# A change to a kernel

A Trainium2 kernel in Tile for eight cores. Each change is traced through the code before it is run; then its result is given, and at the end why.

## The inputs

From the reference program:

~~~python
D_MODEL = 1024
BATCH = 1
SEQ = 256
DEPTH = 1
N_MIXERS = 2
ATTN_HEADS = 8
HEAD_DIM = D_MODEL // ATTN_HEADS
MOBA_BLOCK = 256
MOBA_TOPK = 3
Q_CHUNK = 16
CONV_WIDTH = 3
FFN_HIDDEN = ((-(-8 * D_MODEL // 3) + 255) // 256) * 256
RMS_EPS = 1e-6
N_ATTN_LAYERS = (DEPTH + N_MIXERS - 1) // N_MIXERS
N_CONV_LAYERS = DEPTH // N_MIXERS
kernel_name = "moba_shortconv_hybrid_trunk"
_drawn_inputs = setup_float32
def setup_float32(seed: int = 0) -> dict:
    key = jax.random.key(0)
    ks = jax.random.split(key, 12)
    D, F = D_MODEL, FFN_HIDDEN
    na, nc = N_ATTN_LAYERS, N_CONV_LAYERS
    f32 = jnp.float32
    def w(k, shape, fan_in):
        return jax.random.normal(k, shape, f32) * (fan_in ** -0.5)
    def gain(k, shape):
        return 1.0 + 0.05 * jax.random.normal(k, shape, f32)
    return {
        "x": jax.random.normal(ks[0], (BATCH, SEQ, D), f32),
        "attn_norm": gain(ks[1], (na, D)),
        "attn_w_qkv": w(ks[2], (na, D, 3 * ATTN_HEADS * HEAD_DIM), D),
        "attn_w_o": w(ks[3], (na, ATTN_HEADS * HEAD_DIM, D), ATTN_HEADS * HEAD_DIM),
        "conv_norm": gain(ks[4], (nc, D)),
        "conv_w_in": w(ks[5], (nc, D, 3 * D), D),
        "conv_w": w(ks[6], (nc, CONV_WIDTH, D), CONV_WIDTH),
        "conv_w_out": w(ks[7], (nc, D, D), D),
        "ffn_norm": gain(ks[8], (DEPTH, D)),
        "ffn_w_in": w(ks[9], (DEPTH, D, 2 * F), D),
        "ffn_w_out": w(ks[10], (DEPTH, F, D), F),
        "final_norm": gain(ks[11], (D,)),
    }
def setup_float32(seed=0):
    import zlib
    import numpy as np
    out = dict(_drawn_inputs(seed))
    spreads = {}
    factors = {'attn_norm': 2.971, 'ffn_norm': 3.823}
    for name, (base, spread) in spreads.items():
        noise = np.random.default_rng([zlib.crc32(name.encode()), seed]).standard_normal(out[name].shape)
        drawn = base * np.exp(spread * noise) if base else spread * noise
        out[name] = __import__('jax').numpy.asarray(drawn.astype(out[name].dtype))
    for name, factor in factors.items():
        out[name] = (out[name] * factor).astype(out[name].dtype)
    return out
def setup_inputs():
    return {k: jnp.asarray(v).astype(jnp.bfloat16) for k, v in setup_float32(0).items()}
~~~

## The kernel

This version passes the check below.

~~~python
import concourse.bass as bass
import concourse.tile as tile
from concourse import mybir
BF = mybir.dt.bfloat16
F32 = mybir.dt.float32
R32 = mybir.dt.float32r
AF = mybir.ActivationFunctionType
OP = mybir.AluOpType
AX = mybir.AxisListType
ET = mybir.EngineType
D = 1024
S = 256
NT = 2
FC = 352
FJ = ((slice(0, 256, 2), 128), (slice(1, 256, 2), 128), (slice(256, 352), 96))
SPLIT = "R (a b) f -> S (R a) b f"
EPS = 1e-6
SCALE = 128 ** -0.5
RS = SCALE ** 0.5
NEG = -1e30
MESH = ("core_a", "core_b", "hbm")
def input_shard_spec():
    return {
        "attn_w_o": (None, None, MESH),
        "ffn_w_out": (None, None, MESH),
        "ffn_norm": (None, MESH),
        "final_norm": (MESH,),
    }
def kernel(tc, ins, outs):
    nc = tc.nc
    x = ins["x"]
    out = outs[0]
    pid = nc.sync.partition_id()
    pidT = nc.tensor.partition_id()
    def after(inst, other):
        tc.add_manual_dep(inst.ins, other.ins.name,
                          mybir.DependencyInfo(mybir.DependencyClass.Sync, mybir.DependencyReason.DATA), reason="pace")
    with (
        tc.sbuf_pool(name="w", bufs=1) as wp,
        tc.sbuf_pool(name="tmp", bufs=2) as tp,
        tc.psum_pool(name="ps", bufs=7) as pp,
        tc.psum_pool(name="pw", bufs=1) as pw,
        tc.manual_schedule(engines={ET.PE, ET.DVE, ET.Activation, ET.Pool, ET.SP}),
    ):
        def acc_tile():
            return pp.tile([128, 512], F32, name="acc")
        def tps_tile():
            return pp.tile([128, 8, 128], BF, name="tps", tag="acc")
        xs = [wp.tile([128, D], BF, name=f"x{h}") for h in range(NT)]
        gn = wp.tile([8, 128], BF, name="gn")
        gn2 = wp.tile([1, 128], BF, name="gn2")
        gf1 = wp.tile([1, 128], BF, name="gf1")
        nc.scalar.dma_start(out=xs[0][:], in_=x[0, 0:128, :])
        nc.scalar.dma_start(out=gn[:], in_=ins["attn_norm"][0, :].rearrange("(k p) -> k p", p=128))
        wq = [[wp.tile([128, 4, 128], BF, name=f"wq{t}{c}") for c in range(2)] for t in range(3)]
        wqv = ins["attn_w_qkv"][0, :, :].rearrange("(k p) c -> p k c", p=128)
        for t, c in ((0, 0), (1, 0), (0, 1), (1, 1), (2, 0), (2, 1)):
            if t == 2 and c == 0:
                nc.sync.dma_start(out=gn2[:], in_=ins["ffn_norm"][0:1, :])
                nc.sync.dma_start(out=gf1[:], in_=ins["final_norm"][:].unsqueeze(0))
                nc.sync.dma_start(out=xs[1][:], in_=x[0, 128:256, :])
            nc.sync.dma_start(out=wq[t][c][:], in_=wqv[:, c * 4:c * 4 + 4, bass.ds(pid * 128 + t * D, 128)])
        wo = wp.tile([128, 8, 128], BF, name="wo")
        nc.sync.dma_start(out=wo[:], in_=ins["attn_w_o"][0, :, :].rearrange("(p k) c -> p k c", k=8))
        wi = [wp.tile([128, 2, 2, FC], BF, name=f"wi{c}") for c in range(4)]
        wiv = ins["ffn_w_in"][0, :, :].rearrange("(k p) c -> p k c", p=128)
        def load_wi(c, t, dep=None):
            d = nc.sync.dma_start(out=wi[c][:, :, t, :], in_=wiv[:, c * 2:c * 2 + 2, bass.ds(pid * FC + t * 2816, FC)])
            if dep is not None:
                after(d, dep)
        load_wi(0, 0)
        load_wi(0, 1)
        gfin = wp.tile([128, 128], BF, name="gfin")
        wx = wp.tile([128, 8, 2, 128], BF, name="wx")
        wx2 = wp.tile([96, 8, 128], BF, name="wx2")
        wxv = ins["ffn_w_out"][0, :, :].rearrange("(r f) c -> f r c", r=8)
        def load_wx(a, b, dep):
            after(nc.sync.dma_start(out=wx[:, a:b, :, :].rearrange("p r i c -> p r (i c)"),
                                    in_=wxv[0:256, a:b, :].rearrange("(p i) r c -> p r i c", i=2)), dep)
        def load_wx2(dep):
            for r in range(8):
                after(nc.sync.dma_start(out=wx2[r * 12:r * 12 + 12, :, :],
                                        in_=wxv[256:352, r, :].rearrange("(a b) c -> a b c", b=8)), dep)
        zer = wp.tile([128, 512], BF, name="zer")
        nc.vector.memset(zer[:], 0.0)
        ones = wp.tile([128, 128], BF, name="ones")
        nc.vector.memset(ones[:], 1.0)
        nhalf = wp.tile([128, 2], F32, name="nhalf")
        nc.vector.memset(nhalf[:], -0.5)
        epst = wp.tile([128, 1], F32, name="epst")
        nc.vector.memset(epst[:], EPS)
        eps8 = wp.tile([128, 1], F32, name="eps8")
        nc.vector.memset(eps8[:], EPS * D / 8)
        warm = wp.tile([128, 1], F32, name="warm")
        nc.scalar.activation(warm[:], epst[:], AF.Exp)
        ident = wp.tile([128, 128], BF, name="ident")
        nc.gpsimd.memset(ident[:], 1.0)
        nc.gpsimd.affine_select(out=ident[:], in_=ident[:], pattern=[[-1, 128]], compare_op=OP.is_equal, fill=0.0,
                                base=0, channel_multiplier=1)
        mask = wp.tile([128, 128], BF, name="mask")
        nc.gpsimd.memset(mask[:], 0.0)
        nc.gpsimd.affine_select(out=mask[:], in_=mask[:], pattern=[[-1, 128]], compare_op=OP.is_ge, fill=NEG,
                                base=0, channel_multiplier=1)
        identf = wp.tile([128, 128], F32, name="identf")
        nc.gpsimd.tensor_copy(identf[:], ident[:])
        wps = pw.tile([128, 512], F32, name="wps")
        def spin(n, cols=512):
            for _ in range(n):
                nc.tensor.matmul(wps[:, 0:cols], zer[:, 0:128], zer[:, 0:cols], start=True, stop=True)
        nc.tensor.matmul(wps[:, 0:128], zer[:, 0:128], zer[:, bass.ds(pidT * 16, 128)], start=True, stop=True)
        spin(2)
        spin(1, 256)
        g9 = wp.tile([128, 9], F32, name="g9")
        xTa = [wp.tile([128, 4, 128], BF, name=f"xTa{h}") for h in range(NT)]
        xTb = [wp.tile([128, 2, 128], BF, name=f"xTb{h}") for h in range(NT)]
        xTc = [wp.tile([128, 2, 128], BF, name=f"xTc{h}") for h in range(NT)]
        def xk(k, h):
            return xTa[h][:, k, :] if k < 4 else xTb[h][:, k - 4, :] if k < 6 else xTc[h][:, k - 6, :]
        gps = pp.tile([128, 1024], BF, name="gps", tag="acc")
        nc.tensor.transpose(gps[:, 0:8], gn[:], ident[0:8, 0:8])
        nc.vector.tensor_copy(g9[:, 0:8], gps[:, 0:8])
        txs = [None] * NT
        rs = [wp.tile([128, 1], F32, name=f"rs{h}") for h in range(NT)]
        r = [wp.tile([128, 1], F32, name=f"r{h}") for h in range(NT)]
        rb = [wp.tile([128, 128], F32, name=f"rb{h}") for h in range(NT)]
        qk, va, sps = [None] * NT, [None] * NT, [None] * NT
        qs = [wp.tile([128, 2, 128], F32, name=f"qs{h}") for h in range(NT)]
        v = wp.tile([128, NT, 128], BF, name="v")
        def xpose(h):
            txs[h] = tps_tile(), tps_tile(), tps_tile()
            for k in range(8):
                t, o = (0, k) if k < 4 else (1, k - 4) if k < 6 else (2, k - 6)
                nc.tensor.transpose(txs[h][t][:, o, :], xs[h][:, k * 128:(k + 1) * 128], ident[:])
        def evac(h, a, n):
            dst, t = (xTa[h], txs[h][0]) if a == 0 else (xTb[h], txs[h][1])
            nc.vector.tensor_tensor(dst[:], t[:, 0:n, :], g9[:, a:a + n].unsqueeze(2).to_broadcast([128, n, 128]), OP.mult)
        def evac2(h):
            for k in range(2):
                nc.scalar.activation(xTc[h][:, k, :], txs[h][2][:, k, :], AF.Copy, scale=g9[:, 6 + k:7 + k])
        def square(h):
            ss = wp.tile([128, 1], F32, name=f"ss{h}")
            junk = tp.tile([128, D], BF, name="junk")
            n = 640 if h else D
            nc.scalar.activation(junk[:, 0:n], xs[h][:, 0:n], AF.Square, accum_out=ss[:])
            var = wp.tile([128, 1], F32, name=f"var{h}")
            if h:
                sq = wp.tile([128, 1], F32, name="sq2")
                nc.vector.scalar_tensor_tensor(junk[:, n:D], xs[h][:, n:D], 1.0 / (D * SCALE), xs[h][:, n:D], OP.mult,
                                               OP.mult, accum_out=sq[:])
            nc.gpsimd.tensor_scalar(var[:], ss[:], 1.0 / (D * SCALE), EPS / SCALE, OP.mult, OP.add)
            if h:
                nc.gpsimd.tensor_tensor(var[:], var[:], sq[:], OP.add)
            nc.gpsimd.tensor_tensor(rs[h][:], var[:], nhalf[:, 0:1], OP.pow)
            nc.gpsimd.tensor_scalar(r[h][:], rs[h][:], 1.0 / RS, None, OP.mult)
        def bc(dst, col):
            nc.tensor.matmul(dst, col.bitcast(R32).to_broadcast([128, 128]), identf[:].bitcast(R32), start=True, stop=True)
        def rbc(h):
            rps = acc_tile()
            bc(rps[:, 0:128], rs[h][:])
            (nc.scalar.copy if h else nc.vector.tensor_copy)(rb[h][:], rps[:, 0:128])
        def proj(c, h):
            if c == 0:
                qk[h] = acc_tile()
            for t in range(2):
                for k in range(4):
                    nc.tensor.matmul(qk[h][:, t * 128:(t + 1) * 128], wq[t][c][:, k, :], xk(c * 4 + k, h),
                                     start=t + c + k == 0, stop=t * 8 + c * 4 + k == 15)
        def qkscale(h):
            nc.vector.tensor_tensor(qs[h][:], qk[h][:, 0:256].rearrange("p (t n) -> p t n", t=2),
                                    rb[h][:].unsqueeze(1).to_broadcast([128, 2, 128]), OP.mult)
        def vproj(c, h):
            if c == 0:
                va[h] = acc_tile()
            for k in range(4):
                nc.tensor.matmul(va[h][:, 0:128], xk(c * 4 + k, h), wq[2][c][:, k, :], start=c + k == 0, stop=c * 4 + k == 7)
        def vscale(h):
            if h:
                nc.vector.tensor_scalar(v[:, h, :], va[h][:, 0:128], r[h][:], None, OP.mult)
            else:
                nc.scalar.activation(v[:, h, :], va[h][:, 0:128], AF.Copy, scale=r[h][:])
        def scores(h):
            sps[h] = acc_tile()
            hs = slice(h * 128, (h + 1) * 128)
            nc.tensor.matmul(sps[h][:, hs], ident[:], mask[:], start=True, stop=False)
            nc.tensor.matmul(sps[h][:, hs], qs[h][:, 0, :].bitcast(R32), qs[h][:, 1, :].bitcast(R32), start=False, stop=True)
            if h:
                nc.tensor.matmul(sps[h][:, 0:128], qs[1][:, 0, :].bitcast(R32), qs[0][:, 1, :].bitcast(R32), start=True, stop=True)
        p = [wp.tile([128, (h + 1) * 128], BF, name=f"p{h}") for h in range(NT)]
        pT = [wp.tile([128, h + 1, 128], BF, name=f"pT{h}") for h in range(NT)]
        rsm = [wp.tile([128, 1], F32, name=f"rsm{h}") for h in range(NT)]
        nmx = [wp.tile([128, 1], F32, name=f"nmx{h}") for h in range(NT)]
        sm = [wp.tile([128, 1], F32, name=f"sm{h}") for h in range(NT)]
        dn = [wp.tile([128, 128], F32, name=f"dn{h}") for h in range(NT)]
        at = [wp.tile([128, 128], BF, name=f"at{h}") for h in range(NT)]
        def rowmax(h):
            nc.vector.tensor_reduce(nmx[h][:], sps[h][:, 0:(h + 1) * 128], axis=AX.X, op=OP.max, negate=True)
        def softmax(h):
            nc.scalar.activation(p[h][:], sps[h][:, 0:(h + 1) * 128], AF.Exp, bias=nmx[h][:], accum_out=sm[h][:])
        tpp = [None] * NT
        def pTr(h):
            tpp[h] = tps_tile()
            for j in range(h + 1):
                nc.tensor.transpose(tpp[h][:, j, :], p[h][:, j * 128:(j + 1) * 128], ident[:])
        def den(h):
            dps = acc_tile()
            bc(dps[:, 0:128], rsm[h][:])
            nc.scalar.copy(dn[h][:], dps[:, 0:128])
        def pv(h):
            acc = acc_tile()
            for j in range(h + 1):
                nc.tensor.matmul(acc[:, 0:128], v[:, j, :], pT[h][:, j, :], start=j == 0, stop=j == h)
            return nc.vector.tensor_tensor(at[h][:], acc[:, 0:128], dn[h][:, 0:128], OP.mult)
        atA = [wp.tile([128, 8, 128], BF, name=f"atA{h}") for h in range(NT)]
        x1A = [wp.tile([128, 8, 128], BF, name=f"x1A{h}") for h in range(NT)]
        stA = [wp.tile([128, 8, 1], F32, name=f"stA{h}") for h in range(NT)]
        acA = [[wp.tile([n, 8, 128], BF, name=f"acA{h}{j}") for j, (_, n) in enumerate(FJ)] for h in range(NT)]
        fsA = [wp.tile([128, 9, 1], F32, name=f"fsA{h}") for h in range(NT)]
        fiA = [wp.tile([128, 8, 128], BF, name=f"fiA{h}") for h in range(NT)]
        shared = [t[:] for t in (*atA, *x1A, *stA, *acA[0], *acA[1], *fiA)] + [t[:, 0:8, :] for t in fsA]
        with tc.collective(replica_groups=[list(range(8))], shared_outs=shared, sems=22) as cc:
            sems = list(cc.sems)
            def bcast(dst, src, repeat="R p f -> S p R f"):
                sem = sems.pop()
                inc = cc.remote_dma_broadcast_einops(dst, src, remote_sem=sem, repeat=repeat,
                                                      sizes={"b": 8} if repeat == SPLIT else None)
                cc.wait_inc(sem, inc, acquire=[dst])
                return cc.last_trigger
            xpose(0)
            spin(1)
            evac(0, 0, 4)
            evac(0, 4, 2)
            square(0)
            evac2(0)
            proj(0, 0)
            rbc(0)
            proj(1, 0)
            spin(1)
            qkscale(0)
            scores(0)
            xpose(1)
            square(1)
            rowmax(0)
            tps = tps_tile()
            nc.tensor.transpose(tps[:, 2, 0:1], gn2[:], ident[0:1, 0:1])
            softmax(0)
            evac2(1)
            evac(1, 0, 4)
            vproj(0, 0)
            pTr(0)
            nc.vector.reciprocal(rsm[0][:], sm[0][:])
            evac(1, 4, 2)
            nc.vector.tensor_copy(pT[0][:], tpp[0][:, 0:1, :])
            vproj(1, 0)
            vscale(0)
            nc.vector.tensor_copy(g9[:, 8:9], tps[:, 2, 0:1])
            den(0)
            proj(0, 1)
            last = pv(0)
            for c in (slice(0, 64), slice(64, 128)):
                bcast(atA[0][:, :, c], at[0][:, c], SPLIT)
            for c, t in ((1, 0), (1, 1)):
                load_wi(c, t, last)
            rbc(1)
            proj(1, 1)
            qkscale(1)
            vproj(0, 1)
            vproj(1, 1)
            scores(1)
            rowmax(1)
            x1f = [wp.tile([128, 128], F32, name=f"x1f{h}") for h in range(NT)]
            xg = [wp.tile([128, 128], BF, name=f"xg{h}") for h in range(NT)]
            sqs = [wp.tile([128, 128], BF, name=f"sq{h}") for h in range(NT)]
            HALF = (slice(0, 64), slice(64, 128))
            def oproj_x(h):
                accs = [acc_tile() for _ in HALF]
                for acc, c in zip(accs, HALF):
                    nc.tensor.matmul(acc[:, 0:64], xs[h][:, bass.ds(pidT * 128, 128)], ident[:, c], start=True, stop=False)
                return accs
            def oproj(h, accs):
                for acc, c in zip(accs, HALF):
                    for k in range(8):
                        nc.tensor.matmul(acc[:, 0:64], wo[:, k, :], atA[h][:, k, c], start=False, stop=k == 7)
                    last = nc.vector.tensor_scalar(xg[h][:, c], acc[:, 0:64], g9[:, 8:9], None, OP.mult)
                    bcast(x1A[h][:, :, c], xg[h][:, c])
                return last
            def osq(h, accs):
                n = 128 // len(accs)
                for i, acc in enumerate(accs):
                    nc.scalar.activation(sqs[h][:, i * n:i * n + n], acc[:, 0:n], AF.Square)
            def x1copy(h, accs):
                n = 128 // len(accs)
                for i, acc in enumerate(accs):
                    nc.scalar.activation(x1f[h][:, i * n:i * n + n], acc[:, 0:n], AF.Copy)
            def sumsq(h):
                sacc = acc_tile()
                nc.tensor.matmul(sacc[:, 0:1], sqs[h][:], ones[:, 0:1], start=True, stop=True)
                st = wp.tile([128, 1], F32, name=f"st{h}")
                last = nc.scalar.activation(st[:], sacc[:, 0:1], AF.Identity, bias=eps8[:])
                bcast(stA[h][:], st[:])
                return last
            acc0 = oproj_x(0)
            last = oproj(0, acc0)
            load_wi(2, 0, last)
            load_wi(2, 1, last)
            softmax(1)
            spin(1)
            gps = acc_tile()
            nc.tensor.matmul(gps[:, 0:128], ones[0:1, :], gf1[:], start=True, stop=True)
            osq(0, acc0)
            x1copy(0, acc0)
            pTr(1)
            nc.scalar.copy(pT[1][:], tpp[1][:, 0:2, :])
            nc.vector.reciprocal(rsm[1][:], sm[1][:])
            vscale(1)
            nc.vector.tensor_copy(gfin[:], gps[:, 0:128])
            den(1)
            acc1 = oproj_x(1)
            last = pv(1)
            for c in HALF:
                bcast(atA[1][:, :, c], at[1][:, c], SPLIT)
            sumsq(0)
            load_wi(3, 0, last)
            load_wi(3, 1, last)
            rr = [wp.tile([128, 128], F32, name=f"rr{h}") for h in range(NT)]
            hr = [wp.tile([128, 1], F32, name=f"hr{h}") for h in range(NT)]
            ir = [wp.tile([128, 1], F32, name=f"ir{h}") for h in range(NT)]
            s2s = []
            x1s = [wp.tile([128, 128], BF, name=f"x1s{h}") for h in range(NT)]
            def ffn_norm(h):
                s2 = wp.tile([128, 1], F32, name=f"s2{h}")
                nc.vector.reduce_sum(s2[:], stA[h][:, :, 0], axis=AX.X)
                s2s.append(s2)
            def ffn_norm3(h):
                nc.gpsimd.tensor_tensor(hr[h][:], s2s[h][:], nhalf[:, 0:1], OP.pow)
                nc.gpsimd.tensor_tensor(ir[h][:], s2s[h][:], hr[h][:], OP.mult)
                nc.gpsimd.tensor_scalar(ir[h][:], ir[h][:], D ** -0.5, None, OP.mult)
                nc.gpsimd.tensor_scalar(fsA[h][:, 8, :], s2s[h][:], EPS, None, OP.mult)
            def ffn_norm2(h):
                rps = acc_tile()
                bc(rps[:, 0:128], hr[h][:])
                nc.scalar.activation(rr[h][:], rps[:, 0:128], AF.Copy, scale=0.5 * D ** 0.5)
            x1t = [None] * NT
            def resid(h):
                x1t[h] = acc_tile()
                nc.tensor.matmul(x1t[h][:, 0:128], x1f[h][:].bitcast(R32), identf[:].bitcast(R32), start=True, stop=True)
            def resid2(h):
                nc.scalar.activation(x1s[h][:], x1t[h][:, 0:128], AF.Copy, scale=ir[h][:])
            def up(gu, h, j, k):
                sl, n = FJ[j]
                for t in range(2):
                    nc.tensor.matmul(gu[0:n, t * 128:(t + 1) * 128], wi[k // 2][:, k % 2, t, sl], x1A[h][:, k, :],
                                     start=t + k == 0, stop=t + k == 8)
            def glu(gu, h, j):
                n = FJ[j][1]
                gs = tp.tile([128, 128], F32, name="gs")
                nc.vector.tensor_tensor(gs[:n], gu[:n, 0:128], rr[h][:n], OP.mult)
                t = tp.tile([128, 128], F32, name="t")
                nc.scalar.activation(t[:n], gs[:n], AF.Tanh)
                yield
                m = tp.tile([128, 128], F32, name="m")
                nc.vector.tensor_tensor(m[:n], gs[:n], gu[:n, 128:256], OP.mult)
                yield
                b = wp.tile([n, 128], BF, name=f"b{h}{j}")
                last = nc.vector.scalar_tensor_tensor(b[:], t[:n], 1.0, m[:n], OP.add, OP.mult)
                bcast(acA[h][j][:], b[:], SPLIT) if j == 2 else bcast(acA[h][j][:], b[:])
                yield
            gus = [acc_tile() for _ in FJ]
            resid(0)
            for k in range(4):
                for j in range(3):
                    up(gus[j], 0, j, k)
            ffn_norm(0)
            last = oproj(1, acc1)
            ffn_norm3(0)
            load_wx(0, 4, last)
            load_wx(4, 6, last)
            load_wx(6, 8, last)
            load_wx2(last)
            osq(1, acc1)
            x1copy(1, acc1)
            for j in range(3):
                for k in range(4, 6):
                    up(gus[j], 0, j, k)
            sumsq(1)
            resid(1)
            ffn_norm2(0)
            gl = [glu(gus[j], 0, j) for j in range(3)]
            for k in range(6, 8):
                up(gus[0], 0, 0, k)
            next(gl[0])
            for k in range(6, 8):
                up(gus[1], 0, 1, k)
            next(gl[0])
            next(gl[1])
            next(gl[0])
            ffn_norm(1)
            resid2(0)
            for k in range(6, 8):
                up(gus[2], 0, 2, k)
            next(gl[1])
            next(gl[1])
            next(gl[2])
            next(gl[2])
            next(gl[2])
            ffn_norm3(1)
            for j in range(3):
                gu = acc_tile()
                for k in range(8):
                    up(gu, 1, j, k)
                    if (j, k) == (1, 0):
                        ffn_norm2(1)
                        list(glu(gus[0], 1, 0))
                        resid2(1)
                if j == 0:
                    gus = [gu]
                else:
                    list(glu(gu, 1, j))
            s3 = [wp.tile([128, 1], F32, name=f"s3{h}") for h in range(NT)]
            r3 = [wp.tile([128, 1], F32, name=f"r3{h}") for h in range(NT)]
            fs = [wp.tile([128, 1], F32, name=f"fs{h}") for h in range(NT)]
            fi = [wp.tile([128, 128], BF, name=f"fi{h}") for h in range(NT)]
            facc = []
            for h in range(NT):
                acc = acc_tile()
                facc.append(acc)
                for j in range(3):
                    for rr_ in range(8):
                        nc.tensor.matmul(acc[:, 0:128], acA[h][j][:, rr_, :], wx[:, rr_, j, :] if j < 2 else wx2[:, rr_, :],
                                         start=j + rr_ == 0, stop=j == 2 and rr_ == 7)
                    if j == 0:
                        nc.tensor.matmul(acc[:, 0:128], ident[:], x1s[h][:], start=False, stop=False)
            def fin_send(h):
                junk2 = tp.tile([128, 128], BF, name="junk2")
                nc.scalar.activation(junk2[:], facc[h][:, 0:128], AF.Square, accum_out=fs[h][:])
                bcast(fsA[h][:, 0:8, :], fs[h][:])
            def fin_send2(h):
                nc.vector.scalar_tensor_tensor(fi[h][:], facc[h][:, 0:128], D ** 0.5, gfin[:], OP.mult, OP.mult)
                bcast(fiA[h][:], fi[h][:])
            def fin_norm(h):
                nc.vector.reduce_sum(s3[h][:], fsA[h][:, :, 0], axis=AX.X)
                nc.gpsimd.tensor_tensor(r3[h][:], s3[h][:], nhalf[:, 0:1], OP.pow)
            def fin_out(h):
                o = wp.tile([128, 8, 128], BF, name=f"o{h}")
                for c in range(2):
                    cs = slice(c * 4, c * 4 + 4)
                    nc.vector.tensor_scalar(o[:, cs, :], fiA[h][:, cs, :], r3[h][:], None, OP.mult)
                    nc.sync.dma_start(out=out[0, h * 128:(h + 1) * 128, c * 512:c * 512 + 512],
                                      in_=o[:, cs, :].rearrange("p r c -> p (r c)"))
            fin_send(0)
            fin_send2(0)
            fin_norm(0)
            fin_send(1)
            fin_send2(1)
            fin_out(0)
            fin_norm(1)
            fin_out(1)
~~~

## The check

Each version is built for the chip and then run in the instruction-level simulator with its race detector on. The run must end, and the outputs must be finite and agree with the reference within bounds. A version can fail by a data race, a semaphore race, a deadlock, NaN or inf, wrong values, a read of memory that it has not written, or a refusal by the build. The simulator fills memory that was never written with NaN and refuses most reads of bytes that still belong to an earlier tile. Tile gives a tile its slot at its first write; tiles of one tag take their slots in the order in which the code first writes them, while other ready work may be reordered; a deadlock over slots is found when the kernel is built.

## Change 1, to the kernel above

~~~diff
--- before.py
+++ after.py
@@ -70,6 +70,8 @@
                 after(d, dep)
         load_wi(0, 0)
         load_wi(0, 1)
+        load_wi(1, 0)
+        load_wi(1, 1)
         gfin = wp.tile([128, 128], BF, name="gfin")
         wx = wp.tile([128, 8, 2, 128], BF, name="wx")
         wx2 = wp.tile([96, 8, 128], BF, name="wx2")
@@ -78,9 +80,8 @@
             after(nc.sync.dma_start(out=wx[:, a:b, :, :].rearrange("p r i c -> p r (i c)"),
                                     in_=wxv[0:256, a:b, :].rearrange("(p i) r c -> p r i c", i=2)), dep)
         def load_wx2(dep):
-            for r in range(8):
-                after(nc.sync.dma_start(out=wx2[r * 12:r * 12 + 12, :, :],
-                                        in_=wxv[256:352, r, :].rearrange("(a b) c -> a b c", b=8)), dep)
+            after(nc.sync.dma_start(out=wx2[:].rearrange("(r a) b c -> r a (b c)", a=12),
+                                    in_=wxv[256:352, :, :].rearrange("(a b) r c -> r a b c", b=8)), dep)
         zer = wp.tile([128, 512], BF, name="zer")
         nc.vector.memset(zer[:], 0.0)
         ones = wp.tile([128, 128], BF, name="ones")
@@ -258,8 +259,8 @@
             last = pv(0)
             for c in (slice(0, 64), slice(64, 128)):
                 bcast(atA[0][:, :, c], at[0][:, c], SPLIT)
-            for c, t in ((1, 0), (1, 1)):
-                load_wi(c, t, last)
+            for t in range(2):
+                load_wi(2, t, last)
             rbc(1)
             proj(1, 1)
             qkscale(1)
@@ -300,8 +301,8 @@
                 return last
             acc0 = oproj_x(0)
             last = oproj(0, acc0)
-            load_wi(2, 0, last)
-            load_wi(2, 1, last)
+            load_wi(3, 0, last)
+            load_wi(3, 1, last)
             softmax(1)
             spin(1)
             gps = acc_tile()
@@ -315,12 +316,12 @@
             nc.vector.tensor_copy(gfin[:], gps[:, 0:128])
             den(1)
             acc1 = oproj_x(1)
+            sumsq(0)
             last = pv(1)
             for c in HALF:
                 bcast(atA[1][:, :, c], at[1][:, c], SPLIT)
-            sumsq(0)
-            load_wi(3, 0, last)
-            load_wi(3, 1, last)
+            load_wx(0, 4, last)
+            load_wx(4, 6, last)
             rr = [wp.tile([128, 128], F32, name=f"rr{h}") for h in range(NT)]
             hr = [wp.tile([128, 1], F32, name=f"hr{h}") for h in range(NT)]
             ir = [wp.tile([128, 1], F32, name=f"ir{h}") for h in range(NT)]
@@ -330,8 +331,8 @@
                 s2 = wp.tile([128, 1], F32, name=f"s2{h}")
                 nc.vector.reduce_sum(s2[:], stA[h][:, :, 0], axis=AX.X)
                 s2s.append(s2)
+                nc.gpsimd.tensor_tensor(hr[h][:], s2[:], nhalf[:, 0:1], OP.pow)
             def ffn_norm3(h):
-                nc.gpsimd.tensor_tensor(hr[h][:], s2s[h][:], nhalf[:, 0:1], OP.pow)
                 nc.gpsimd.tensor_tensor(ir[h][:], s2s[h][:], hr[h][:], OP.mult)
                 nc.gpsimd.tensor_scalar(ir[h][:], ir[h][:], D ** -0.5, None, OP.mult)
                 nc.gpsimd.tensor_scalar(fsA[h][:, 8, :], s2s[h][:], EPS, None, OP.mult)
@@ -366,40 +367,35 @@
                 yield
             gus = [acc_tile() for _ in FJ]
             resid(0)
+            ffn_norm(0)
+            ffn_norm3(0)
             for k in range(4):
                 for j in range(3):
                     up(gus[j], 0, j, k)
-            ffn_norm(0)
             last = oproj(1, acc1)
-            ffn_norm3(0)
-            load_wx(0, 4, last)
-            load_wx(4, 6, last)
             load_wx(6, 8, last)
             load_wx2(last)
+            ffn_norm2(0)
             osq(1, acc1)
+            gl = [glu(gus[j], 0, j) for j in range(3)]
+            for k in range(4, 8):
+                up(gus[0], 0, 0, k)
+            sumsq(1)
+            next(gl[0])
             x1copy(1, acc1)
-            for j in range(3):
-                for k in range(4, 6):
-                    up(gus[j], 0, j, k)
-            sumsq(1)
+            for k in range(4, 8):
+                up(gus[1], 0, 1, k)
             resid(1)
-            ffn_norm2(0)
-            gl = [glu(gus[j], 0, j) for j in range(3)]
-            for k in range(6, 8):
-                up(gus[0], 0, 0, k)
-            next(gl[0])
-            for k in range(6, 8):
-                up(gus[1], 0, 1, k)
             next(gl[0])
             next(gl[1])
             next(gl[0])
+            resid2(0)
             ffn_norm(1)
-            resid2(0)
-            for k in range(6, 8):
+            for k in range(4, 8):
                 up(gus[2], 0, 2, k)
             next(gl[1])
+            next(gl[2])
             next(gl[1])
-            next(gl[2])
             next(gl[2])
             next(gl[2])
             ffn_norm3(1)
~~~

### Trace

1. The hunks, in order.
   a. `load_wi(1, 0)` and `load_wi(1, 1)` move to the start, with no dependency.
   b. `load_wx2`: eight DMAs become one, with destination `wx2[:].rearrange("(r a) b c -> r a (b c)", a=12)`.
   c. After `pv(0)`, `wi[2]` is loaded in place of `wi[1]`.
   d. After `oproj(0)`, `wi[3]` is loaded in place of `wi[2]`.
   e. `sumsq(0)` goes ahead of `pv(1)`; `load_wx(0, 4)` and `load_wx(4, 6)` now follow `pv(1)`.
   f. The `pow` into `hr[h]` moves from `ffn_norm3` into `ffn_norm`.
   g. `ffn_norm(0)` and `ffn_norm3(0)` go ahead of the first `up` calls. `ffn_norm2(0)` goes ahead of `osq(1)`, and `x1copy(1)` comes after the first `next(gl[0])`. The k = 4..7 loops are regrouped, as are the `gl` steps. The tags touched are `acc` (7 slots), `gs`, `t` and `m` (2 each).

2. Weight coverage (a, c, d). The reader is `wi[k // 2][:, k % 2, t, sl]`. The calls are now (0,0), (0,1), (1,0), (1,1), then (2,t) with `last = pv(0)`, then (3,t) with `last` from `oproj(0)`. All four tiles and both t are each loaded once. No dependency comes from later code: `pv(0)` and `oproj(0)` precede every `up`. `wx` chunks 0:4, 4:6 and 6:8 are each loaded once, before the final matmuls. Closed by the list of calls.

3. Index map of `load_wx2`. Before, `wx2[r*12+a, b, c]` took `wxv[256+8a+b, r, c]`. After, destination index (r, a, b·128+c) is partition 12r+a, and source `"(a b) r c -> r a b c"` with b = 8 gives row 256+8a+b of chunk r. First: r=0, a=0 gives partition 0, rows 256..263. Middle: r=4, a=5 gives partition 53, rows 296..303. Last: r=7, a=11 gives partition 95, rows 344..351. Both sides hold 8·12·1024 elements. The source has one dimension more than the destination, as the printed `load_wx` has too ([128,4,256] against [128,4,2,128]), so the dimension counts need not match. The logical map is the same.

4. Is that destination legal? Its dimensions are r (step 12 partitions, count 8), a (step 1 partition, count 12) and 1024 elements. The Trainium skill's DMA page warns that a non-leading SBUF dimension stepping whole partitions builds and runs but mis-addresses, because the partition comes from dim 0 only. Taken literally, a is such a dimension, and 11 of every 12 rows would go astray. Against that, r steps exactly 12 times a's step, so (r a) is a uniform run of 96 partitions. It folds to `[96][1024]`, which is the plain tile. The warning's example `(k p) f -> p k f` swaps the two and cannot fold. Nothing printed shows whether the fold is made. This stays a real risk, and the deciding lines are not here.

5. `sumsq(0)` before `pv(1)`. It reads `sqs[0]`, written by `osq(0)`, which is earlier on ScalarE. ScalarE order is `osq(0)`, `x1copy(0)`, the `pT[1]` copy, the `dn[1]` copy, then `st0`. PE order is den, `oproj_x(1)`, `sacc`, then the pv matmuls. `sacc` needs a slot; of the earlier tiles, `va1`, `acc0`, `gps`, `tpp1` and `dps` have all their readers earlier in code: `vscale(1)`, `x1copy(0)`, the `gfin` copy, the `pT[1]` copy, the `dn` copy. None waits on `sacc` or on `pv(1)`. The returned `last` is still the one from `pv(1)`. No cycle.

6. Semaphores. Pops: atA 4, x1A 4, stA 2, acA 6, fsA 2, fiA 2, which makes 20 of 22. Each broadcast still has its own semaphore; `st0` and the two `atA[1]` halves only swap which ones they pop. Every core runs the same order, so the pairing agrees across cores.

7. `hr` producer. `ffn_norm(h)` writes `s2` on VectorE, then `hr[h]` on GpSimd. The readers are `ffn_norm3` (`ir`) and `ffn_norm2` (`bc`). For h=0 all three run in that order; for h=1, `ffn_norm(1)` comes before `ffn_norm3(1)` and `ffn_norm2(1)`. The operands are [128,1] fp32 in SBUF, as before. Written before read in both trips.

8. Does `ffn_norm(0)` ahead of `oproj(1)` block across cores? VectorE waits there for `stA[0]` from all cores. Each core sends it in `sumsq(0)`, which needs `oproj(0)` and hence `atA[0]`. The `atA[1]` sends also precede the wait in code. Nothing the wait needs lies after it. Likewise `ffn_norm(1)` waits for `stA[1]`, sent in `sumsq(1)`, which follows `osq(1)` and `oproj(1)`; none needs the `m` or `b` steps that come after the wait. Even if the `hr` pow holds GpSimd, the sends it needs are earlier in the program.

9. PSUM slots in the regrouped part, the tightest place. Order of first writes: `acc1` (2 tiles), `sacc0`, pv, `x1t[0]`, three `gus`, then `rps` of `ffn_norm2(0)`, `sacc1`, `x1t[1]`. At `rps`, the live tiles are `acc1` ×2 (read until `x1copy(1)`), `x1t[0]` and `gus` ×3, which is 6. One of 7 slots is free, since `sacc0` and the pv tile are finished. A strict ring would hand `rps` the second `acc1` slot, and `x1copy(1)` sits behind the `rr` activation on ScalarE, a cycle. Tile, however, allocates from a pool of free slots, so `rps` takes the free one.

10. Next, `sacc1`. With 6 live plus `rps`, it needs `rps` released. Its reader, the `rr` activation, precedes `osq(1)` on ScalarE, and `sacc1` needs `sqs[1]` from `osq(1)` anyway. So it is released by then. `x1t[1]` needs `x1f[1]`, written by `x1copy(1)`, which also ends `acc1`'s use; three slots are then available. The h=1 `gu` tiles come after `resid2(0)` and the `gl` reads. Exactly 7 at the peak, and it closes.

11. ScalarE against PE there: `rr`, `osq(1)`, `st1`, tanh of `gl[0]`, `x1copy(1)`. The tanh needs `gs`, hence `gus[0]` with k = 4..7, which PE issues before `sumsq(1)`. `st1` needs `sacc1`, issued before the `gus[1]` loops. `resid(1)` comes after those loops and needs only `x1copy(1)`. No loop.

12. Accumulation flags. Each `gus[j]` lies in its own tile; start only at t+k=0 and stop at t=1, k=7. k still runs 0..3 then 4..7 for each j, so the regrouping leaves each group whole.

13. Rotating tiles. `gs2` takes the slot of `gs0`, last read by `m0`; `t2` takes that of `t0`, last read by `b0`; `m2` that of `m0`, read by `b0`. The steps run gl0 three times, then gl1 m, gl2 tanh, gl1 b, gl2 m, gl2 b. Every release precedes its reuse. Each generator gets exactly three `next` calls, so all three `acA[0]` broadcasts are issued.

14. Weighing. The orderings, semaphores and slots close. The riskiest new access is the single `wx2` DMA, with partitions over r and a; it is held up by step 3's map and by (r a) being 96 uniform partitions. If it is not folded, `wx2` would be left mostly unwritten or the operand refused. The forecast is a pass, with that reservation.

Verdict before the run: it passes the check (chance of passing: 64 in 100).

### Result

The version read memory that it had not written, or went out of bounds.

~~~text
concourse.bass_interp.WorkerFailure: Worker process crashed during simulation: 1 (exit code 1), 2 (exit code 1), 3 (exit code 1), 4 (exit code 1), 5 (exit code 1), 6 (exit code 1), 7 (exit code 1), 8 (exit code 1)
Worker 1 raised ValueError: wx2_146: access pattern [[12288, 8], [1, 12288]] at element offset 0, with 2-byte elements, spans bytes [0, 24576) of each partition, counted from the tensor's first byte there, but the tensor's bytes there are [0, 2048). On trn2 a run past the end does not wrap into the next partition: it lands on whatever is allocated after the tensor in the same one. Keep the access inside the tensor, or allocate one tensor that covers the whole range
(The other workers' errors are in this exception's `raised`, and on stderr.)
~~~

## Trying a fix

Step 4 found it. In `[[12288, 8], [1, 12288]]`, 12288 = 12·1024: only r remains in dim 0, while a joins the elements, giving 24576 bytes against `wx2`'s 2048. As a cure, each r therefore gets its own DMA over 12 partitions, a in dim 0.

~~~diff
--- before.py
+++ after.py
@@ -81,6 +81,7 @@
                                     in_=wxv[0:256, a:b, :].rearrange("(p i) r c -> p r i c", i=2)), dep)
         def load_wx2(dep):
-            after(nc.sync.dma_start(out=wx2[:].rearrange("(r a) b c -> r a (b c)", a=12),
-                                    in_=wxv[256:352, :, :].rearrange("(a b) r c -> r a b c", b=8)), dep)
+            for r in range(8):
+                after(nc.sync.dma_start(out=wx2[r * 12:r * 12 + 12, :, :],
+                                        in_=wxv[256:352, r, :].rearrange("(a b) c -> a b c", b=8)), dep)
         zer = wp.tile([128, 512], BF, name="zer")
         nc.vector.memset(zer[:], 0.0)
~~~

Each DMA now has a in dim 0 and 1024 elements per partition, 2048 bytes, and the eight slices cover partitions 0 to 95 once. These are the lines of the passing kernel. No tile or collective semaphore is added; the only cost is seven more DMAs. What remains is a fault hidden by the crash, above all in the cross-core waits, which recount without a cycle. A pass is likely. Chance of passing: 88 in 100.

The patched version was refused by the build.

~~~text
[INTERNAL_ERROR] [NCC_INLA001] Unhandled exception with message: === BIR verification failed ===
Reason: Instruction output is consumed by FP32r matmult I-259 but is not rounded to FP32r
Instruction: I-168
Opcode: TensorCopy
Instruction Source: (TensorCopy: I-168)Source Kernel "test_kernel:timed_kernel"File "kernel.py",line 107
~~~

### A second try, on top of the first

The build names another fault, and the out-of-bounds `wx2` access, which the simulator reported, has not been run again. Line 107 is `nc.gpsimd.tensor_copy(identf[:], ident[:])`, the TensorCopy I-168. It writes `identf` as F32, while I-259 reads it as FP32r through `.bitcast(R32)`; a bitcast relabels bytes and rounds nothing. No changed line touches either side, so why the first kernel passed is not shown. `rs`, `rsm`, `hr`, `qs` and `x1f` carry the same slip: an F32 write, then an R32 read in `bc`, `scores` or `resid`. Here an R32 read needs an R32 write: either six kinds of producer on three engines write R32, or four matmuls read F32. The readers are chosen, because no engine's rounding then matters and the stored values are used as written.

~~~diff
--- before.py
+++ after.py
@@ -156,5 +156,5 @@
             nc.gpsimd.tensor_scalar(r[h][:], rs[h][:], 1.0 / RS, None, OP.mult)
         def bc(dst, col):
-            nc.tensor.matmul(dst, col.bitcast(R32).to_broadcast([128, 128]), identf[:].bitcast(R32), start=True, stop=True)
+            nc.tensor.matmul(dst, col.to_broadcast([128, 128]), identf[:], start=True, stop=True)
         def rbc(h):
             rps = acc_tile()
@@ -185,7 +185,7 @@
             hs = slice(h * 128, (h + 1) * 128)
             nc.tensor.matmul(sps[h][:, hs], ident[:], mask[:], start=True, stop=False)
-            nc.tensor.matmul(sps[h][:, hs], qs[h][:, 0, :].bitcast(R32), qs[h][:, 1, :].bitcast(R32), start=False, stop=True)
+            nc.tensor.matmul(sps[h][:, hs], qs[h][:, 0, :], qs[h][:, 1, :], start=False, stop=True)
             if h:
-                nc.tensor.matmul(sps[h][:, 0:128], qs[1][:, 0, :].bitcast(R32), qs[0][:, 1, :].bitcast(R32), start=True, stop=True)
+                nc.tensor.matmul(sps[h][:, 0:128], qs[1][:, 0, :], qs[0][:, 1, :], start=True, stop=True)
         p = [wp.tile([128, (h + 1) * 128], BF, name=f"p{h}") for h in range(NT)]
         pT = [wp.tile([128, h + 1, 128], BF, name=f"pT{h}") for h in range(NT)]
@@ -345,5 +345,5 @@
             def resid(h):
                 x1t[h] = acc_tile()
-                nc.tensor.matmul(x1t[h][:, 0:128], x1f[h][:].bitcast(R32), identf[:].bitcast(R32), start=True, stop=True)
+                nc.tensor.matmul(x1t[h][:, 0:128], x1f[h][:], identf[:], start=True, stop=True)
             def resid2(h):
                 nc.scalar.activation(x1s[h][:], x1t[h][:, 0:128], AF.Copy, scale=ir[h][:])
~~~

No FP32r matmul is left, so no operand needs rounding. In all four matmuls both operands are F32, and shapes, tiles, semaphores and start flags stay as they were. The values can only come closer to the reference. The new risks are a build rule for plain F32 matmuls, above all for the broadcast stationary operand, and a further refusal that this one hid. Both are small beside the cure. Chance of passing: 82 in 100.

The patched version passed the check.

The pass confirms both patches together: in-bounds `wx2` loads and a build without FP32r matmuls (not run on a chip). They cure what was reported, giving up the single `wx2` DMA and FP32r in four matmul lines. "No changed line touches either side" is too wide: the matmul lines and the `identf` copy are unchanged, but the call `ffn_norm2(0)`, which reads `identf`, and the `pow` that writes `hr[h]` were moved. Which matmul I-259 is, is not printed. "can only come closer to the reference" is unproven. Writing R32 in the producers was the alternative.

## Why change 1 failed

The rule is in the Trainium skill's DMA page: an SBUF operand's partitions come from dim 0 alone. The loop slice `wx2[r * 12:r * 12 + 12, :, :]` had kept them there. On a chip such patterns build, run and land in unrelated SBUF bytes (measured on trn2, by that page); this kernel was not run on one.

The second rule is the build's, as its message puts it for the TensorCopy I-168: an instruction's output that an FP32r matmul consumes is to be rounded to FP32r. Why the first kernel passed is not shown.

The trace in hindsight. Step 4 went wrong. It quoted the rule, worked out that a literal reading would misplace 11 of every 12 rows, and then set that aside because "(r a) is a uniform run of 96 partitions". It asked only whether r folds with a, not whether a folds with (b c), whose steps and counts also join. It called the deciding lines absent, although the rearrange string and the shape `[96, 8, 128]` are printed.

Step 14 makes the fold a ground for the pass, although its reservation, "the operand refused", is what happened. Step 3's logical index map is right, but does not show how partitions are addressed.

Steps 5 and 8 to 12 agree with the pass of the patched version, which keeps those orders. Step 13's list is inexact: gl1's first step, `gs` and tanh, runs between gl0's second and third, but each release it names still precedes the reuse. No step looked at the FP32r reads, whose lines the change left as they stood in a kernel that had passed.

To carry over. When several SBUF DMAs over partition ranges are merged into one, write out the destination's [step, count] list and check that every partition sits in dim 0; a split such as `(r a)` leaves the inner factor as a run along one partition's row.
